# A change to a kernel

A Trainium2 kernel in Tile for eight cores. Each change is traced through the code before it is run; then its result is given, and at the end why.

## The inputs

From the reference program:

~~~python
D_MODEL = 1024
BATCH = 1
SEQ = 4096
DEPTH = 1
D_MIX = D_MODEL
D_ATTN = D_MIX // 2
D_POOL = D_MIX - D_ATTN
HEAD_DIM = 64
N_Q_HEADS = D_ATTN // HEAD_DIM
N_KV_HEADS = 2
Q_PER_KV = N_Q_HEADS // N_KV_HEADS
D_KV = N_KV_HEADS * HEAD_DIM
WINDOW = 128
BLOCK = 128
N_BUCKETS = 32
MAX_DISTANCE = 128
POOL_WINDOWS = (2, 4, 8, 16)
N_POOL_GROUPS = len(POOL_WINDOWS)
POOL_GROUP = D_POOL // N_POOL_GROUPS
D_IN = 2 * D_ATTN + 2 * D_KV + 2 * D_POOL
EPS = 1e-6
NEG = -1e30
kernel_name = "hymba_bidir_swa_pool_hybrid"
_drawn_inputs = setup_float32
def setup_float32(seed: int = 0) -> dict:
    key = jax.random.key(0)
    ks = jax.random.split(key, 10)
    f32 = jnp.float32
    x = jax.random.normal(ks[0], (BATCH, SEQ, D_MODEL), f32)
    pre_norm_g = 1.0 + 0.05 * jax.random.normal(ks[1], (DEPTH, D_MODEL), f32)
    w_in = jax.random.normal(ks[2], (DEPTH, D_MODEL, D_IN), f32) * D_MODEL ** -0.5
    rel_bias = 0.5 * jax.random.normal(ks[3], (N_BUCKETS, N_Q_HEADS), f32)
    attn_sink = 0.5 * jax.random.normal(ks[4], (DEPTH, N_Q_HEADS), f32)
    pool_w = jax.random.normal(ks[5], (DEPTH, N_POOL_GROUPS, POOL_GROUP, POOL_GROUP), f32) * POOL_GROUP ** -0.5
    pool_scale = 1.0 + 0.1 * jax.random.normal(ks[6], (DEPTH, D_POOL), f32)
    w_out = jax.random.normal(ks[7], (DEPTH, D_MIX, D_MODEL), f32) * D_MIX ** -0.5
    post_norm_g = 1.0 + 0.05 * jax.random.normal(ks[8], (DEPTH, D_MODEL), f32)
    return {"x": x, "pre_norm_g": pre_norm_g, "w_in": w_in, "rel_bias": rel_bias,
            "attn_sink": attn_sink, "pool_w": pool_w, "pool_scale": pool_scale,
            "w_out": w_out, "post_norm_g": post_norm_g}
def setup_float32(seed=0):
    import zlib
    import numpy as np
    out = dict(_drawn_inputs(seed))
    spreads = {}
    factors = {'attn_sink': 8.0}
    for name, (base, spread) in spreads.items():
        noise = np.random.default_rng([zlib.crc32(name.encode()), seed]).standard_normal(out[name].shape)
        drawn = base * np.exp(spread * noise) if base else spread * noise
        out[name] = __import__('jax').numpy.asarray(drawn.astype(out[name].dtype))
    for name, factor in factors.items():
        out[name] = (out[name] * factor).astype(out[name].dtype)
    return out
def setup_inputs():
    return {k: jnp.asarray(v).astype(jnp.bfloat16) for k, v in setup_float32(0).items()}
~~~

## The kernel

This version passes the check below.

~~~python
import numpy as np
import ml_dtypes
from concourse import mybir, bass
from concourse.libnrt import logical_to_physical_core_id, PhysicalAddress, get_dma_mask_from_physical
BF = mybir.dt.bfloat16
F32 = mybir.dt.float32
AF = mybir.ActivationFunctionType
OP = mybir.AluOpType
NB = 4
NEG = -1e30
SEQ = 4096
EPS = 1e-6
def input_shard_spec():
    return {"x": (None, ("core_a", "core_b", "hbm"), None)}
def core_of(arm, r):
    phys = logical_to_physical_core_id(arm.logical - arm.logical % 8 + r, arm.node_id_4)
    return PhysicalAddress.from_phys(phys, node_id=arm.node_id_4)
def bucket(rel):
    n = abs(rel)
    r = 16 if rel > 0 else 0
    if n < 8:
        return r + n
    k = 0
    while n * n >= 64 * 2 ** (k + 1):
        k += 1
    return r + min(8 + k, 15)
def bucket_table():
    t = np.zeros((33, 512), np.float32)
    for i in range(512):
        rel = i - 255
        if abs(rel) <= 128:
            t[bucket(rel), i] = 1.0
        else:
            t[32, i] = NEG
    return t.astype(ml_dtypes.bfloat16)
def pool_coef(t, s, w):
    left = w // 2
    right = w - 1 - left
    lo, hi = max(t - left, 0), min(t + right + 1, SEQ)
    c = 1.0 / (hi - lo) if lo <= s < hi else 0.0
    return 0.5 * (c - (1.0 if s == t else 0.0))
def pool_tables():
    ws = (2, 4, 8, 16)
    W = 4 * 16
    mid = np.zeros((128, 4, 144), np.float32)
    for g, w in enumerate(ws):
        base = 1024
        for s in range(128):
            for t in range(128):
                mid[s, g, t] = pool_coef(base + t, base + s, w)
            for t in range(8):
                mid[s, g, 128 + t] = pool_coef(base + t, base - 128 + s, w)
                mid[s, g, 136 + t] = pool_coef(base + 120 + t, base + 128 + s, w)
    per = np.zeros((8, 128, 4, 272), np.float32)
    for c in range(8):
        per[c, :, :, 0:128] = mid[:, :, 0:128]
        per[c, :, :, 128:256] = mid[:, :, 0:128]
        b0, b3 = c * 512, c * 512 + 384
        for g, w in enumerate(ws):
            for s in range(16):
                for t in range(16):
                    if b0 == 0:
                        per[c, s, g, t] = pool_coef(b0 + t, b0 + s, w)
                    if b3 + 128 == SEQ:
                        per[c, 112 + s, g, 128 + 112 + t] = pool_coef(b3 + 112 + t, b3 + 112 + s, w)
            for s in range(64):
                for t in range(8):
                    if b0 > 0:
                        per[c, s, g, 256 + t] = pool_coef(b0 + t, b0 - 64 + s, w)
                    if b3 + 128 < SEQ:
                        per[c, 64 + s, g, 264 + t] = pool_coef(b3 + 120 + t, b3 + 128 + s, w)
    bf = ml_dtypes.bfloat16
    return mid.reshape(128, -1).astype(bf), per.reshape(1024, -1).astype(bf)
def kernel(tc, ins, outs):
    nc = tc.nc
    PE, POOL = mybir.EngineType.PE, mybir.EngineType.Pool
    out = outs[0]
    xv = ins["x"][:].flatten_outer_dims()
    w_in = ins["w_in"][:].flatten_outer_dims().rearrange("(k p) e -> p k e", p=128)
    w_out = ins["w_out"][:].flatten_outer_dims().rearrange("(k p) e -> p k e", p=128)
    cst_np = np.zeros((128, 640), ml_dtypes.bfloat16)
    cst_np[:, 0:128] = np.eye(128)
    cst_np[0:33, 128:640] = bucket_table()
    cst_d = nc.inline_tensor(cst_np, name="cst")
    mid_np, per_np = pool_tables()
    mid_d = nc.inline_tensor(mid_np, name="poolmid")
    per_d = nc.inline_tensor(per_np, name="poolper")
    msk = np.zeros((1024, 2), np.float32)
    msk[0:128, 0] = NEG
    msk[896:1024, 1] = NEG
    msk_d = nc.inline_tensor(msk, name="edgemask")
    fdram = nc.dram_tensor("fbias", (8, 512), BF)
    with tc.tile_pool(name="base", bufs=1) as base, \
            tc.tile_pool(name="psum", bufs=1, space=bass.MemoryType.PSUM) as ps:
        def proj(shape=(128, 512), dt=F32):
            return ps.tile(list(shape), dt, tag="proj", bufs=8, name="proj")
        xo = [base.tile([128, 1024], BF, name=f"x{b}") for b in range(NB)]
        cst = base.tile([128, 640], BF, name="cst")
        gp12 = base.tile([8, 128], BF, name="gp12")
        snk = base.tile([128, 8], BF, name="snk")
        em = base.tile([128, 2], F32, name="em")
        rb = base.tile([33, 8], BF, name="rb")
        mhalf = base.tile([128, 1], F32, name="mhalf")
        nc.gpsimd.memset(mhalf[:], -0.5)
        heps = base.tile([128, 1], F32, name="heps")
        nc.gpsimd.memset(heps[:], EPS)
        warm = base.tile([128, 2], F32, name="warm")
        nc.scalar.activation(warm[:, 0:1], mhalf[:], AF.Exp)
        nc.gpsimd.tensor_tensor(warm[:, 1:2], warm[:, 0:1], mhalf[:], OP.pow)
        def loadx(b):
            nc.sync.dma_start(out=xo[b][:], in_=xv[b * 128:(b + 1) * 128, :])
        loadx(0)
        loadx(1)
        nc.sync.dma_start(out=cst[:], in_=cst_d[:])
        nc.sync.dma_start(out=gp12[:], in_=ins["pre_norm_g"][:].flatten().rearrange("(k p) -> k p", p=128))
        loadx(2)
        loadx(3)
        nc.sync.dma_start(out=rb[0:32, :], in_=ins["rel_bias"][:])
        idn, bt = cst[:, 0:128], cst[0:33, 128:640]
        nc.gpsimd.memset(rb[32:33, :], 1.0)
        KV = base.tile([128, 6, 384], BF, name="KV")
        QT = base.tile([128, 4, NB, 128], BF, name="QT")
        U = [base.tile([128, 512], BF, name=f"U{j}") for j in range(5)]
        sga = base.tile([128, 4, 512], BF, name="sga")
        sgp = base.tile([128, 4, 512], BF, name="sgp")
        aT = base.tile([128, 4, 512], BF, name="aT")
        pT = base.tile([128, 4, 512], BF, name="pT")
        wo = base.tile([128, 8, 1024], BF, name="wo")
        gpo = base.tile([128, 1024], BF, name="gpo")
        bias = [base.tile([128, 8, 384], BF, name=f"bias{i}") for i in range(3)]
        pmid = base.tile([128, 4, 144], BF, name="pmid")
        pper = base.tile([128, 4, 272], BF, name="pper")
        pw = base.tile([128, 4, 128], BF, name="pw")
        pscale = base.tile([128, 4, 128], BF, name="pscale")
        gT = base.tile([128, 8], F32, name="gT")
        snkn = base.tile([128, 8], F32, name="snkn")
        ys = [base.tile([128, 1024], BF, name=f"y{b}") for b in range(3)]
        sbh = [base.tile([128, 388], F32, name=f"sb{h}") for h in range(8)]
        xq = base.tile([128, 4, 256], BF, name="xq")
        gpo4 = base.tile([128, 256], BF, name="gpo4")
        quad = base.tile([128, 128], F32, name="quad")
        qsum = base.tile([128, 32], F32, name="qsum")
        zz = base.tile([128, 512], BF, name="zz")
        syn = base.tile([128, 8, 8], BF, name="syn")
        nc.vector.memset(zz[:], 0.0)
        for j in (0, 5):
            nc.vector.memset(KV[:, j, :], 0.0)
        nc.vector.memset(U[4][:], 0.0)
        with tc.tile_pool(name="win", bufs=1) as wp:
            ep_cm = tc.tile_pool(name="early", bufs=1)
            W = wp.tile([128, 8, 1536], BF, name="W")
            xT = wp.tile([128, 8, 512], BF, name="xT")
            ep = ep_cm.__enter__()
            Wq = ep.tile([128, 8, 768], BF, name="Wq")
            def wcol(k, lo, n):
                return Wq[:, k, lo:lo + n] if lo < 768 else W[:, k, lo - 768:lo - 768 + n]
            def loadw(lo, hi):
                dst = Wq[:, :, lo:hi] if lo < 768 else W[:, :, lo - 768:hi - 768]
                nc.sync.dma_start(out=dst, in_=w_in[:, :, lo:hi])
            loadw(512, 768)
            nc.sync.dma_start(out=snk[:], in_=ins["attn_sink"][:].flatten_outer_dims().broadcast_to([128, 8]))
            loadw(0, 512)
            def inproj(dst, lo):
                for k in range(8):
                    nc.tensor.matmul(dst[:], lhsT=wcol(k, lo, 128), rhs=xT[:, k, :], start=k == 0, stop=k == 7)
            def rows(dst, b, lo, n, ks=(4, 5, 6, 7, 0, 1, 2, 3)):
                for m, k in enumerate(ks):
                    nc.tensor.matmul(dst, lhsT=xT[:, k, b * 128:(b + 1) * 128], rhs=wcol(k, lo, n), start=m == 0, stop=m == 7)
            def silu(dst, p):
                th = base.tile([128, 512], F32, tag="th", bufs=2, name="th")
                nc.scalar.activation(th[:], p[:], AF.Tanh, scale=0.5)
                nc.vector.scalar_tensor_tensor(dst, th[:], 1.0, p[:], OP.add, OP.mult)
            with tc.manual_schedule(engines={PE, POOL, mybir.EngineType.DVE, mybir.EngineType.Activation, mybir.EngineType.SP}):
                wps = ps.tile([128, 512], F32, tag="proj", bufs=8, name="wps")
                for i in range(8):
                    nc.tensor.matmul(wps[:], lhsT=zz[:, 0:128], rhs=zz[:], start=True, stop=True)
                tp0 = proj((128, 8), BF)
                nc.tensor.transpose(tp0[:], gp12[:], cst[0:8, 0:8])
                def spin(n):
                    for i in range(n):
                        nc.tensor.matmul(wps[:], lhsT=zz[:, 0:128], rhs=zz[:], start=True, stop=True)
                def stats(b):
                    m = base.tile([128, 4], F32, tag="ms", bufs=4, name="ms")
                    sq = ep.tile([128, 1024], BF, tag="sqa", bufs=2, name="sqa")
                    if b != 2:
                        nc.scalar.activation(sq[:, 0:512], xo[b][:, 0:512], AF.Square, scale=1.0 / 32, accum_out=m[:, 0:1])
                        nc.vector.tensor_tensor_reduce(sq[:, 512:1024], xo[b][:, 512:1024], xo[b][:, 512:1024], 1.0 / 1024, EPS, OP.mult, OP.add, m[:, 1:2])
                        nc.gpsimd.tensor_tensor(m[:, 2:3], m[:, 0:1], m[:, 1:2], OP.add)
                    else:
                        nc.scalar.activation(sq[:], xo[b][:], AF.Square, scale=1.0 / 32, accum_out=m[:, 0:1])
                        nc.gpsimd.tensor_scalar(m[:, 2:3], m[:, 0:1], EPS, 1.0, OP.add, OP.mult)
                    nc.gpsimd.tensor_tensor(m[:, 3:4], m[:, 2:3], mhalf[:], OP.pow)
                    ms[b] = m
                xss = {}
                def scale(b):
                    xss[b] = ep.tile([128, 1024], BF, tag="xs", bufs=3, name="xs")
                    nc.vector.tensor_scalar(xss[b][:], xo[b][:], ms[b][:, 3:4], None, OP.mult)
                def xpose(b):
                    if b % 2 == 0:
                        tps[b // 2] = [ps.tile([128, 4, 256], BF, tag="proj", bufs=8, name="xtp") for _ in range(2)]
                    tp = tps[b // 2]
                    for k in range(8):
                        nc.tensor.transpose(tp[k // 4][:, k % 4, (b % 2) * 128:(b % 2) * 128 + 128], xss[b][:, k * 128:(k + 1) * 128], idn)
                def evac(pr, ks, eng):
                    for k in ks:
                        dst, src_ = xT[:, k, pr * 256:(pr + 1) * 256], tps[pr][k // 4][:, k % 4, :]
                        if eng == "a":
                            nc.scalar.activation(dst, src_, AF.Copy, scale=gT[:, k:k + 1])
                        else:
                            nc.vector.tensor_scalar(dst, src_, gT[:, k:k + 1], None, OP.mult)
                def vproj(b, p):
                    rows(p[:, (b % 2) * 128:(b % 2) * 128 + 128], b, 640, 128, range(8))
                def vcopy(b, p):
                    nc.vector.tensor_copy(KV[:, b:b + 2, 256:384], p[:, 0:256].rearrange("p (b c) -> p b c", b=2))
                def kproj(pr):
                    p = proj((128, 256))
                    for k in range(8):
                        nc.tensor.matmul(p[:], lhsT=wcol(k, 512, 128), rhs=xT[:, k, pr * 256:(pr + 1) * 256], start=k == 0, stop=k == 7)
                    for kv in range(2):
                        for r in range(2):
                            c = kv * 128
                            dst = KV[64 * r:64 * r + 64, 1 + 2 * pr:3 + 2 * pr, c:c + 128]
                            srcp = p[64 * kv:64 * kv + 64, :].rearrange("p (b c) -> p b c", b=2)
                            if kv == r:
                                nc.vector.tensor_copy(dst, srcp)
                            else:
                                nc.scalar.activation(dst, srcp, AF.Copy)
                tps = {}
                ms = {}
                stats(0)
                stats(1)
                nc.vector.tensor_copy(gT[:], tp0[:])
                scale(0)
                spin(1)
                xpose(0)
                scale(1)
                spin(1)
                xpose(1)
                stats(2)
                fps = proj()
                nc.tensor.matmul(fps[0:8, :], lhsT=rb[:], rhs=bt, start=True, stop=True)
                fsb = base.tile([8, 512], BF, name="fsb")
                stats(3)
                spin(1)
                evac(0, (4, 5, 6, 7), "a")
                evac(0, (0, 1), "d")
                scale(2)
                evac(0, (2, 3), "d")
                xpose(2)
                scale(3)
                nc.scalar.activation(fsb[:], fps[0:8, :], AF.Copy)
                fw = nc.scalar.dma_start(out=fdram[:], in_=fsb[:])
                loadw(768, 1280)
                src = bass.AP(fdram, 0, [[1, 128], [512, 8], [1, 384]])
                fr = nc.sync.dma_start(out=bias[1][:], in_=src)
                tc.add_manual_dep(fr.ins, fw.ins.name, mybir.DependencyInfo(mybir.DependencyClass.Sync, mybir.DependencyReason.DATA), reason="bias table")
                pv0 = proj((128, 256))
                vproj(0, pv0)
                xpose(3)
                vproj(1, pv0)
                evac(1, (0, 1, 2, 3), "d")
                evac(1, (4, 5, 6, 7), "a")
                vcopy(1, pv0)
                kproj(0)
                nc.vector.tensor_scalar(snkn[:], snk[:], -1.0, None, OP.mult)
                pv1 = proj((128, 256))
                vproj(2, pv1)
                vproj(3, pv1)
                vcopy(3, pv1)
                kproj(1)
                for h in range(8):
                    nc.vector.tensor_copy(sbh[h][:, 384:385], snkn[:, h:h + 1])
                nc.vector.tensor_reduce(qsum[:], idn.rearrange("p (g c) -> p c g", g=4), mybir.AxisListType.X, OP.add)
                nc.vector.tensor_copy(quad[:].rearrange("p (g c) -> p g c", g=4), qsum[:].unsqueeze(1).broadcast_to([128, 4, 32]))
                pid = nc.sync.partition_id()
                pid_a = nc.scalar.partition_id()
                loadw(1280, 1792)
                nc.sync.dma_start(out=em[:], in_=msk_d[:][bass.ds(pid * 128, 128), :])
                loadw(1792, 2304)
                nc.sync.dma_start(out=pmid[:], in_=mid_d[:].rearrange("p (g c) -> p g c", g=4))
                nc.sync.dma_start(out=pper[:], in_=per_d[:][bass.ds(pid * 128, 128), :].rearrange("p (g c) -> p g c", g=4))
                nc.sync.dma_start(out=pw[:], in_=ins["pool_w"][:].flatten_outer_dims().rearrange("(g c) d -> c g d", g=4))
                nc.sync.dma_start(out=pscale[:].rearrange("p g d -> p (g d)"), in_=ins["pool_scale"][:].flatten_outer_dims().broadcast_to([128, 512]))
                for g in range(4):
                    nc.sync.dma_start(out=xq[32 * g:32 * g + 32], in_=xv[384:512, g * 256:(g + 1) * 256].rearrange("(c p) d -> p c d", p=32))
                    nc.sync.dma_start(out=gpo4[32 * g:32 * g + 32, :], in_=ins["post_norm_g"][:].flatten_outer_dims()[:, g * 256:(g + 1) * 256].broadcast_to([32, 256]))
                for i in range(2):
                    nc.sync.dma_start(out=wo[:, i * 4:(i + 1) * 4, :], in_=w_out[:, i * 4:(i + 1) * 4, :])
                nc.sync.dma_start(out=gpo[:], in_=ins["post_norm_g"][:].flatten_outer_dims().broadcast_to([128, 1024]))
            halo = [KV[:, 0, :], KV[:, 5, :]]
            def exchange(cc, sem, pairs, acq):
                for arm in tc.SwitchCoreId([POOL], n=128):
                    rank = arm.logical % 8
                    tot = 0
                    for (dr, dst, src_) in pairs:
                        if 0 <= rank + dr < 8:
                            to = core_of(arm, rank + dr)
                            cc.remote_dma(dst, src_, remote_sem=sem, pid=to.pnc, routing_id=to.rid,
                                          dma_engine_mask=get_dma_mask_from_physical(arm.pa.phys, to.phys))
                        if 0 <= rank - dr < 8:
                            fr_ = core_of(arm, rank - dr)
                            tot += get_dma_mask_from_physical(fr_.phys, arm.pa.phys).bit_count()
                    cc.wait_entry_barrier(synchronizes=acq)
                    cc.wait_inc(sem, tot, acquire=acq)
            with tc.collective(replica_groups=[list(range(8))], shared_outs=halo + [U[4][:], syn[:]], sems=3) as cc:
                exchange(cc, cc.sems[0], [(1, KV[:, 0, :], KV[:, 4, :]), (-1, KV[:, 5, :], KV[:, 1, :])], halo)
                with tc.manual_schedule(engines={PE}):
                    def qproj(j):
                        p = proj()
                        inproj(p, j * 128)
                        nc.scalar.activation(QT[:, j, :, ::-1], p[:].rearrange("p (b q) -> p b q", b=4), AF.Copy, scale=0.125)
                    qproj(0)
                    for i, lo in ((0, 0), (2, 256)):
                        nc.gpsimd.tensor_copy(bias[i][:, :, 128 - lo // 2:384 - lo // 2], bias[1][:, :, 128 - lo // 2:384 - lo // 2])
                        nc.gpsimd.tensor_scalar(bias[i][:, :, lo:lo + 128], bias[1][:, :, lo:lo + 128], em[:, i // 2:i // 2 + 1], 0.0, OP.add, OP.add)
                    nc.gpsimd.tensor_tensor(pw[:], pw[:], pscale[:], OP.mult)
                    def ga(j):
                        p = proj()
                        inproj(p, 768 + j * 128)
                        silu(sga[:, j, :], p)
                    def gp(b):
                        p = proj((128, 4, 128))
                        for g in range(4):
                            for k in range(8):
                                nc.tensor.matmul(p[:, g, :], lhsT=wcol(k, 1792 + g * 128, 128), rhs=xT[:, k, b * 128:(b + 1) * 128], start=k == 0, stop=k == 7)
                        th = base.tile([128, 4, 128], F32, tag="th", bufs=2, name="th")
                        nc.scalar.activation(th[:], p[:], AF.Tanh, scale=0.5)
                        nc.vector.scalar_tensor_tensor(sgp[:, :, b * 128:(b + 1) * 128], th[:], 1.0, p[:], OP.add, OP.mult)
                    def uproj(b):
                        p = proj()
                        rows(p[:], b, 1280, 512)
                        nc.scalar.activation(U[b][:], p[:], AF.Copy)
                    order = (1, 2, 0, 3)
                    PTs, Ps, dgs = {}, {}, {}
                    def scores(D):
                        b = order[D // 2]
                        btile = bias[0 if b == 0 else (2 if b == 3 else 1)]
                        ss = []
                        for j in (2 * (D % 2), 2 * (D % 2) + 1):
                            for r in range(2):
                                c = j // 2 * 128
                                s_ = ps.tile([128, 3, 128], F32, tag="proj", bufs=8, name="S")
                                nc.tensor.matmul(s_[:], lhsT=QT[64 * r:64 * r + 64, j, b, :], rhs=KV[64 * r:64 * r + 64, b:b + 3, c:c + 128],
                                                 start=True, stop=True)
                                ss.append((j, r, s_))
                        for p2 in range(2):
                            nm = base.tile([128, 6], F32, tag="nm", bufs=5, name="nm")
                            for j, r, s_ in ss[2 * p2:2 * p2 + 2]:
                                h = 2 * j + r
                                sb = sbh[h]
                                nc.vector.tensor_tensor_reduce(sb[:, 0:384], s_[:].rearrange("p a b -> p (a b)"), btile[:, h, :], -1.0, snkn[:, h:h + 1],
                                                               OP.add, OP.min, nm[:, r:r + 1])
                                P = base.tile([128, 388], BF, tag="P", bufs=8, name="P")
                                nc.scalar.activation(P[:, 0:385], sb[:, 0:385], AF.Exp, bias=nm[:, r:r + 1], scale=-1.0, accum_out=nm[:, 2 + r:3 + r])
                                Ps.setdefault(2 * D + j % 2, []).append(P)
                            nc.vector.reciprocal(nm[:, 4:6], nm[:, 2:4])
                            dg = base.tile([128, 2, 128], BF, tag="dg", bufs=4, name="dg")
                            for r in range(2):
                                nc.vector.tensor_scalar(dg[:, r, :], idn, nm[:, 4 + r:5 + r], 0.5, OP.mult, OP.mult)
                            dgs[2 * D + p2] = dg
                    def transposes(s):
                        b, j = order[s // 4], s % 4
                        if j == 0:
                            PTs[b] = base.tile([128, 3, 8, 128], BF, tag="PT", bufs=2, name="PT")
                        for r in range(2):
                            tps = ps.tile([128, 3, 128], F32, tag="proj", bufs=8, name="tps")
                            for kb in range(3):
                                nc.tensor.matmul(tps[:, kb, :], lhsT=Ps[s][r][:, kb * 128:(kb + 1) * 128], rhs=dgs[s][:, r, :], start=True, stop=True)
                            nc.scalar.activation(PTs[b][:, :, 2 * j + r, :], tps[:], AF.Copy)
                    def pv(b, kvs=(0, 1)):
                        o = proj((128, 4, 128))
                        for kv in kvs:
                            for kb in range(3):
                                for r in range(2):
                                    nc.tensor.matmul(o[64 * r:64 * r + 64, kv * 2:kv * 2 + 2, :],
                                                     lhsT=KV[:, b + kb, 256 + kv * 64:320 + kv * 64],
                                                     rhs=PTs[b][:, kb, kv * 4 + r:kv * 4 + 4:2, :], start=kb == 0, stop=kb == 2)
                        lo, hi = 2 * kvs[0], 2 * kvs[-1] + 2
                        nc.vector.tensor_tensor(aT[:, lo:hi, b * 128:(b + 1) * 128], o[:, lo:hi, ::-1], sga[:, lo:hi, b * 128:(b + 1) * 128], OP.mult)
                    T = transposes
                    qproj(1), qproj(2)
                    scores(0)
                    qproj(3), ga(0)
                    scores(1)
                    ga(1), T(0), ga(2), T(1)
                    scores(2)
                    ga(3), T(2), uproj(3), T(3)
                    scores(3)
                    uproj(0), T(4)
                exchange(cc, cc.sems[1], [(1, U[4][0:64, :], U[3][64:128, :]), (-1, U[4][64:128, :], U[0][0:64, :])], [U[4][:]])
                cc.remote_dma_broadcast_einops(syn[:], zz[:, 0:8], remote_sem=cc.sems[2], repeat="R p f -> S p R f")
                cc.wait_inc(cc.sems[2], 16, acquire=[syn[:]])
            ep_cm.__exit__(None, None, None)
            lp_cm = tc.tile_pool(name="late", bufs=1)
            lp = lp_cm.__enter__()
            stage = lp.tile([128, 7, 1024], BF, name="stage")
            last = lp.tile([128, 4, 8, 256], BF, name="last")
            with tc.manual_schedule(engines={PE}):
                yTs = {}
                def poolA(b):
                    p = proj((128, 4, 128))
                    for g in range(4):
                        prev, nxt = pmid[:, g, 128:136], pmid[:, g, 136:144]
                        terms = [(b, pper[:, g, 0:128] if b == 0 else (pper[:, g, 128:256] if b == 3 else pmid[:, g, 0:128]), 0),
                                 (4, pper[:, g, 256:264], 0) if b == 0 else (b - 1, prev, 0),
                                 (4, pper[:, g, 264:272], 120) if b == 3 else (b + 1, nxt, 120)]
                        for m, (u, tab, c) in enumerate(terms):
                            nc.tensor.matmul(p[:, g, c:c + tab.shape[-1]], lhsT=U[u][:, g * 128:(g + 1) * 128], rhs=tab,
                                             start=g == 0 and m == 0, stop=g == 3 and m == 2)
                    yT = base.tile([128, 4, 128], BF, tag="yT", bufs=2, name="yT")
                    nc.scalar.activation(yT[:], p[:], AF.Copy)
                    yTs[b] = yT
                def poolB(b):
                    p2 = proj((128, 4, 128))
                    for g in range(4):
                        nc.tensor.matmul(p2[:, g, :], lhsT=pw[:, g, :], rhs=yTs[b][:, g, :], start=True, stop=True)
                    nc.vector.tensor_tensor(pT[:, :, b * 128:(b + 1) * 128], p2[:], sgp[:, :, b * 128:(b + 1) * 128], OP.mult)
                uproj(1), T(5), pv(1), T(6), uproj(2), T(7)
                scores(4)
                gp(1), poolA(1), pv(2), T(8), poolB(1), gp(2)
                scores(5)
                poolA(2)
                mxs, sts, ws = {}, {}, {}
                def outmm(b, i, es, stop=False):
                    first = (b, i) not in mxs
                    if first:
                        mxs[b, i] = proj()
                    for n, e in enumerate(es):
                        src_ = aT if e < 4 else pT
                        nc.tensor.matmul(mxs[b, i][:], lhsT=src_[:, e % 4, b * 128:(b + 1) * 128],
                                         rhs=wo[:, e, i * 512:(i + 1) * 512], start=first and n == 0, stop=stop and n == len(es) - 1)
                def outhalf(b, i, es=(4, 5, 6, 7, 0, 1, 2, 3)):
                    outmm(b, i, es, True)
                    if b not in sts:
                        sts[b] = base.tile([128, 6], F32, tag="st", bufs=2, name="st")
                    mx, st = mxs[b, i], sts[b]
                    sq2 = base.tile([128, 512], BF, tag="sq2", bufs=1, name="sq2")
                    nc.scalar.activation(sq2[:], mx[:], AF.Square, scale=1.0 / 32, accum_out=st[:, i:i + 1])
                    w = ws[b, i] = base.tile([128, 512], F32, tag="w", bufs=2, name="w")
                    nc.vector.tensor_tensor(w[:], mx[:], gpo[:, i * 512:(i + 1) * 512], OP.mult)
                    if i == 0:
                        return
                    nc.gpsimd.tensor_scalar(st[:, 2:3], st[:, 0:1], EPS, st[:, 1:2], OP.add, OP.add)
                    nc.gpsimd.tensor_tensor(st[:, 3:4], st[:, 2:3], mhalf[:], OP.pow)
                    t = base.tile([128, 512], BF, tag="t", bufs=2, name="t")
                    nc.gpsimd.tensor_tensor(t[:], ws[b, 1][:], st[:, 3:4].broadcast_to([128, 512]), OP.mult)
                    nc.vector.scalar_tensor_tensor(ys[b][:, 0:512], ws[b, 0][:], st[:, 3:4], xo[b][:, 0:512], OP.mult, OP.add)
                    nc.gpsimd.tensor_tensor(ys[b][:, 512:1024], t[:], xo[b][:, 512:1024], OP.add)
                outhalf(1, 0), poolB(2), T(9), outhalf(1, 1), gp(0), T(10)
                scores(6)
                outhalf(2, 0), poolA(0), T(11), outhalf(2, 1), poolB(0), pv(0), outmm(0, 0, (4, 5, 6, 7))
                scores(7)
                outmm(0, 1, (4, 5, 6, 7)), outhalf(0, 0, (0, 1, 2, 3)), T(12), outhalf(0, 1, (0, 1, 2, 3)), T(13), poolA(3)
                gp(3), pv(3, (0,)), T(14), T(15), poolB(3)
            ACT = mybir.EngineType.Activation
            with tc.manual_schedule(engines={PE, ACT}):
                ors, rt = {}, {}
                def outrow(c, es, first=False, last_=False):
                    if first:
                        ors[c] = proj((128, 256))
                    for n, e in enumerate(es):
                        src_ = aT if e < 4 else pT
                        for g in range(4):
                            nc.tensor.matmul(ors[c][32 * g:32 * g + 32, :], lhsT=src_[:, e % 4, 384 + 32 * c:416 + 32 * c],
                                             rhs=wo[:, e, g * 256:(g + 1) * 256], start=first and n == 0, stop=last_ and n == len(es) - 1,
                                             tile_position=(0, 32 * g))
                def rowsq(c):
                    sts[3, c] = base.tile([128, 6], F32, tag="sr", bufs=4, name="sr")
                    ws[3, c] = base.tile([128, 256], F32, tag="wr", bufs=4, name="wr")
                    st, o = sts[3, c], ors[c]
                    sq2 = base.tile([128, 256], BF, tag="sqr", bufs=2, name="sqr")
                    nc.scalar.activation(sq2[:], o[:], AF.Square, scale=1.0 / 32, accum_out=st[:, 0:1])
                    nc.vector.tensor_tensor(ws[3, c][:], o[:], gpo4[:], OP.mult)
                def rowy(c):
                    st = sts[3, c]
                    tot = proj((128, 1))
                    nc.tensor.matmul(tot[:], lhsT=quad[:], rhs=st[:, 0:1], start=True, stop=True)
                    rt[c] = nc.scalar.activation(st[:, 3:4], tot[:], AF.Sqrt, bias=heps[:])
                    nc.vector.reciprocal(st[:, 4:5], st[:, 3:4])
                    nc.vector.scalar_tensor_tensor(last[:, c, 0, :], ws[3, c][:], st[:, 4:5], xq[:, c, :], OP.mult, OP.add)
                nc.scalar.activation(warm[:, 0:1], PTs[3][:, 2, 7, 0:1], AF.Sqrt, bias=heps[:])
                for c in range(4):
                    outrow(c, (0, 1), True)
                pv(3, (1,))
                outrow(0, (4, 5, 6, 7)), outrow(1, (4, 5, 6, 7)), outrow(0, (2, 3), False, True), rowsq(0)
                outrow(1, (2, 3), False, True), rowsq(1), outrow(2, (4, 5, 6, 7)), rowy(0), outrow(2, (2, 3), False, True), rowsq(2)
                rowy(1), outrow(3, (4, 5, 6, 7, 2, 3), False, True), rowsq(3), rowy(2), rowy(3)
            with tc.tile_pool(name="hop", bufs=1, space=bass.MemoryType.DRAM) as hp:
                ov = out[:].flatten_outer_dims().rearrange("(r b p) d -> p r b d", r=8, p=128)
                is0, is0a = pid == 0, pid_a == 0
                hop = hp.tile([7, 2, 128, 1024], BF, name="hop")
                hopv = hop[:].rearrange("r b p d -> p r b d")
                o32 = out[:].flatten_outer_dims().rearrange("(r t p) d -> p r t d", r=8, p=32)
                pieces = []
                for view, b in ((hopv[:, :, 0, :], 1), (hopv[:, :, 1, :], 2), (stage[:], 0)):
                    for c in (0, 512):
                        pieces.append((view[:, :, c:c + 512], ys[b][:, c:c + 512], ov[:, :, b, c:c + 512]))
                for c in range(4):
                    pieces.append((last[:, c, 1:8, :], last[:, c, 0, :], None))
                with tc.collective(replica_groups=[list(range(8))], shared_outs=[hop[:], stage[:], last[:, :, 1:8, :]], sems=len(pieces) + 1) as cc:
                    sent = cc.sems[len(pieces)]
                    for n, (view, src_, _) in enumerate(pieces):
                        sem = cc.sems[n]
                        for arm in tc.SwitchCoreId([POOL], n=128):
                            rank = arm.logical % 8
                            pa0 = core_of(arm, 0)
                            if rank:
                                mask = get_dma_mask_from_physical(arm.pa.phys, pa0.phys)
                                cc.remote_dma(view[:, rank - 1], src_, remote_sem=sem, local_sem=sent,
                                              pid=pa0.pnc, routing_id=pa0.rid, dma_engine_mask=mask)
                                if n == len(pieces) - 1:
                                    cc.wait_inc(sent, len(pieces) * mask.bit_count(), acquire_for_writing=[pc[1] for pc in pieces], block_collective=True)
                            else:
                                cc.wait_entry_barrier(synchronizes=[view])
                                tot = sum(get_dma_mask_from_physical(core_of(arm, r).phys, pa0.phys).bit_count() for r in range(1, 8))
                                cc.wait_inc(sem, tot, acquire=[view])
                with tc.manual_schedule(engines={ACT, mybir.EngineType.SP}):
                    for n, (view, src_, dst) in enumerate(pieces):
                        if n < 6:
                            nc.sync.dma_start(out=dst[:, 0], in_=src_, cond=is0)
                            nc.sync.dma_start(out=dst[:, 1:8], in_=view, cond=is0)
                            continue
                        c = n - 6
                        for g in (0, 2, 1, 3):
                            eng, cond = (nc.sync, is0) if g < 2 else (nc.scalar, is0a)
                            d = eng.dma_start(out=o32[:, :, 12 + c, g * 256:(g + 1) * 256], in_=last[32 * g:32 * g + 32, c], cond=cond)
                            tc.add_manual_dep(d.ins, rt[3].ins.name, mybir.DependencyInfo(mybir.DependencyClass.NoSync, mybir.DependencyReason.DATA), reason="order")
            lp_cm.__exit__(None, None, None)
~~~

## The check

Each version is built for the chip and then run in the instruction-level simulator with its race detector on. The run must end, and the outputs must be finite and agree with the reference within bounds. A version can fail by a data race, a semaphore race, a deadlock, NaN or inf, wrong values, a read of memory that it has not written, or a refusal by the build. The simulator fills memory that was never written with NaN and refuses most reads of bytes that still belong to an earlier tile. Tile gives a tile its slot at its first write; tiles of one tag take their slots in the order in which the code first writes them, while other ready work may be reordered; a deadlock over slots is found when the kernel is built.

## Change 1, to the kernel above

~~~diff
--- before.py
+++ after.py
@@ -148,15 +148,20 @@
         nc.vector.memset(U[4][:], 0.0)
         with tc.tile_pool(name="win", bufs=1) as wp:
             ep_cm = tc.tile_pool(name="early", bufs=1)
-            W = wp.tile([128, 8, 1536], BF, name="W")
             xT = wp.tile([128, 8, 512], BF, name="xT")
+            Wp = wp.tile([128, 8, 512], BF, name="Wp")
             ep = ep_cm.__enter__()
             Wq = ep.tile([128, 8, 768], BF, name="Wq")
+            Wu = ep.tile([128, 8, 1024], BF, name="Wu")
+            wparts = ((0, 768, Wq), (768, 1792, Wu), (1792, 2304, Wp))
+            def wpart(lo):
+                return next((w, lo - a) for a, b, w in wparts if a <= lo < b)
             def wcol(k, lo, n):
-                return Wq[:, k, lo:lo + n] if lo < 768 else W[:, k, lo - 768:lo - 768 + n]
+                w, c = wpart(lo)
+                return w[:, k, c:c + n]
             def loadw(lo, hi):
-                dst = Wq[:, :, lo:hi] if lo < 768 else W[:, :, lo - 768:hi - 768]
-                nc.sync.dma_start(out=dst, in_=w_in[:, :, lo:hi])
+                w, c = wpart(lo)
+                nc.sync.dma_start(out=w[:, :, c:c + hi - lo], in_=w_in[:, :, lo:hi])
             loadw(512, 768)
             nc.sync.dma_start(out=snk[:], in_=ins["attn_sink"][:].flatten_outer_dims().broadcast_to([128, 8]))
             loadw(0, 512)
@@ -390,11 +395,6 @@
                 exchange(cc, cc.sems[1], [(1, U[4][0:64, :], U[3][64:128, :]), (-1, U[4][64:128, :], U[0][0:64, :])], [U[4][:]])
                 cc.remote_dma_broadcast_einops(syn[:], zz[:, 0:8], remote_sem=cc.sems[2], repeat="R p f -> S p R f")
                 cc.wait_inc(cc.sems[2], 16, acquire=[syn[:]])
-            ep_cm.__exit__(None, None, None)
-            lp_cm = tc.tile_pool(name="late", bufs=1)
-            lp = lp_cm.__enter__()
-            stage = lp.tile([128, 7, 1024], BF, name="stage")
-            last = lp.tile([128, 4, 8, 256], BF, name="last")
             with tc.manual_schedule(engines={PE}):
                 yTs = {}
                 def poolA(b):
@@ -416,6 +416,11 @@
                         nc.tensor.matmul(p2[:, g, :], lhsT=pw[:, g, :], rhs=yTs[b][:, g, :], start=True, stop=True)
                     nc.vector.tensor_tensor(pT[:, :, b * 128:(b + 1) * 128], p2[:], sgp[:, :, b * 128:(b + 1) * 128], OP.mult)
                 uproj(1), T(5), pv(1), T(6), uproj(2), T(7)
+                ep_cm.__exit__(None, None, None)
+                lp_cm = tc.tile_pool(name="late", bufs=1)
+                lp = lp_cm.__enter__()
+                stage = lp.tile([128, 7, 3, 1024], BF, name="stage")
+                last = lp.tile([128, 4, 8, 256], BF, name="last")
                 scores(4)
                 gp(1), poolA(1), pv(2), T(8), poolB(1), gp(2)
                 scores(5)
@@ -488,16 +493,14 @@
             with tc.tile_pool(name="hop", bufs=1, space=bass.MemoryType.DRAM) as hp:
                 ov = out[:].flatten_outer_dims().rearrange("(r b p) d -> p r b d", r=8, p=128)
                 is0, is0a = pid == 0, pid_a == 0
-                hop = hp.tile([7, 2, 128, 1024], BF, name="hop")
-                hopv = hop[:].rearrange("r b p d -> p r b d")
                 o32 = out[:].flatten_outer_dims().rearrange("(r t p) d -> p r t d", r=8, p=32)
                 pieces = []
-                for view, b in ((hopv[:, :, 0, :], 1), (hopv[:, :, 1, :], 2), (stage[:], 0)):
+                for view, b in ((stage[:, :, 0, :], 1), (stage[:, :, 1, :], 2), (stage[:, :, 2, :], 0)):
                     for c in (0, 512):
                         pieces.append((view[:, :, c:c + 512], ys[b][:, c:c + 512], ov[:, :, b, c:c + 512]))
                 for c in range(4):
                     pieces.append((last[:, c, 1:8, :], last[:, c, 0, :], None))
-                with tc.collective(replica_groups=[list(range(8))], shared_outs=[hop[:], stage[:], last[:, :, 1:8, :]], sems=len(pieces) + 1) as cc:
+                with tc.collective(replica_groups=[list(range(8))], shared_outs=[stage[:], last[:, :, 1:8, :]], sems=len(pieces) + 1) as cc:
                     sent = cc.sems[len(pieces)]
                     for n, (view, src_, _) in enumerate(pieces):
                         sem = cc.sems[n]
~~~

### Trace

1. The diff, hunk by hunk.
- Hunk 1: `W` [128, 8, 1536] leaves pool `win`. `Wp` [128, 8, 512] joins `win`, and `Wu` [128, 8, 1024] joins `early`. `wcol` and `loadw` now go through `wparts`.
- Hunk 2: the exit of `early`, the opening of `late`, `stage` and `last` leave their place after the first collective.
- Hunk 3: the same lines come back after `uproj(1), T(5), pv(1), T(6), uproj(2), T(7)`, and `stage` becomes [128, 7, 3, 1024].
- Hunk 4: the DRAM tile `hop` and `hopv` go. The first six pieces all view `stage`, and `shared_outs` loses `hop[:]`.

2. Does each column still land in and come from the right tile?
- `loadw(512, 768)` gives `Wq`, c = 512, to 768. `loadw(0, 512)` gives `Wq`, c = 0.
- `loadw(768, 1280)` gives `Wu`, c = 0, to 512. `loadw(1280, 1792)` gives `Wu`, c = 512, to 1024.
- `loadw(1792, 2304)` gives `Wp`, c = 0, to 512. No load straddles a boundary.
- Reads: `kproj` at 512 and `vproj` at 640 use `Wq`, as does `qproj` at j * 128. `ga(3)` starts at 768 + 384 = 1152, so `Wu` 384:512. `uproj` at 1280 with n = 512 uses `Wu` 512:1024. `gp` with g = 3 starts at 2176, so `Wp` 384:512.
- Every read has its writer under the same name, so the split closes on `wparts`.

3. Are there reads of `early` tiles after the moved exit?
- `ga` runs for j = 0..3 inside the first collective, and `qproj` likewise.
- `uproj(3)` and `uproj(0)` come before the exit. `uproj(1)` and `uproj(2)` stand on the line directly above it.
- The later weight reads are `gp(1)`, `gp(2)`, `gp(0)` and `gp(3)`, all from `Wp`, and `xT`. Both of those live in `win`, which stays open.
- The `sqa` and `xs` users are in the first schedule block. No read through a closed pool remains.

4. Do the piece shapes agree?
- `stage[:, :, 0, :]` is [128, 7, 1024]; with `c:c + 512` it is [128, 7, 512].
- `view[:, rank - 1]` is [128, 512], equal to `ys[1][:, 0:512]`. For rank 1 the index is 0, for rank 4 it is 3, for rank 7 it is 6.
- `dst[:, 1:8]` is [128, 7, 512], equal to the view.
- The three b slots hold blocks 1, 2 and 0, matching `ov[:, :, b, ...]`.
- Dim 0 stays the partition, as the Trainium skill's SBUF page demands of operands. The shapes close.

5. Could a remote write land in `stage` before rank 0 is done with the `Wq`/`Wu` bytes there?
- The arm for rank 0 runs `cc.wait_entry_barrier(synchronizes=[view])`, and `stage[:]` is in `shared_outs`. That names the region the barrier protects, and `uproj(2)` is the last reader to release it.
- The semaphores `cc.sems[0..9]` and `sent` (index 10) keep their counts: `len(pieces)` is still 6 + 4 = 10, and `sems=len(pieces) + 1` is 11.
- The increments per piece come from the same masks, so the waits are unaffected.

6. Is there a cycle over the slots? `stage` needs `early` freed. That needs `uproj(2)`, which needs weights, `xT` and PSUM tag `proj`. None of these waits on the second collective. `last` is first written by `rowy`, much later. No cycle shows.

7. Space. The growth is not small: `late` goes from 14336 + 16384 = 30720 bytes per partition to 43008 + 16384 = 59392. `win` goes from 24576 + 8192 = 32768 to 8192 + 8192 = 16384. The net growth in the late phase is 28672 − 16384 = 12288 bytes, so the total must be formed.

8. Pool `base`, named tiles, in bytes per partition.
- `xo` 8192, `cst` 1280, `gp12` 256, six tiny tiles about 192 with padding: 9920.
- `KV` 4608, `QT` 4096, `U` 5120: 23744.
- `sga`, `sgp`, `aT`, `pT` 16384: 40128. `wo` 16384: 56512. `gpo` 2048: 58560.
- `bias` 3 * 6144 = 18432: 76992. `pmid` 1152, `pper` 2176, `pw` 1024, `pscale` 1024: 82368.
- `gT`, `snkn` 64: 82432. `ys` 6144: 88576. `sbh` 8 * 1552 = 12416: 100992.
- `xq` 2048, `gpo4` 512, `quad` 512, `qsum` 128, `zz` 1024, `syn` 128: 105344.

9. Pool `base`, tags with their `bufs`.
- `th` 4096, `ms` 64, `fsb` 1024, `nm` 120: 110648.
- `P` 8 * 776 = 6208, `dg` 2048, `PT` 2 * 6144 = 12288: 131192.
- `yT` 2048, `st` 48, `sq2` 1024, `w` 4096, `t` 2048: 140456.
- `sr` 96, `wr` 4096, `sqr` 1024: 145672. Padding of small and odd tiles adds a few hundred bytes, so about 146000.

10. The phases.
- Early phase, old: 145672 + 32768 + (12288 + 4096 + 6144 = 22528) = 200968. New: 145672 + 16384 + 38912 = 200968, unchanged.
- Late phase, old: 145672 + 32768 + 30720 = 209160.
- Late phase, new: 145672 + 16384 + 59392 = 221448.

11. What is the limit? The Trainium skill's SBUF page gives 224 KiB active per partition on trn2, less 16 KiB for DMA-descriptor scratch, so about 208 KiB = 212992 bytes. The old late phase fits with 3832 bytes to spare. The new one exceeds the limit by 221448 − 212992 = 8456 bytes even without padding.

12. Can the excess be an artefact of counting?
- `win` closes only after the whole tail, so `xT` and `Wp` stay held while `late` is open. `base` is open throughout, and its tags keep their slots.
- Removing `hop` saves DRAM only.
- The one escape would be that the scratch is not reserved: 229376 bytes would hold 221448. The printed code has no `nc.gpsimd.dma_start`, but no line gives the scratch back.

13. Weighing. The dataflow of the new version holds: columns, shapes, semaphores and the barrier all close, and no race or hang appears. What remains is the late pool, about 8.3 KiB over the usable SBUF. It is met at slot allocation, before any simulation, on every schedule. The forecast is that the build refuses the kernel for lack of SBUF space; the doubt is whether the 16 KiB scratch is really withheld here.

Verdict before the run: the build refuses it (chance of passing: 25 in 100).

### Result

The version was refused by the build.

~~~text
ValueError: Not enough space for pool "late" with 58 kb per partition, max_allocated=0 in MemoryType.SB. There was 49.125 kb per partition left
Pool allocated at kernel.py:481
~~~

## Trying a fix

Step 11 already found this fault. The message's 58 kb is step 7's 59392 bytes for `late`, and 49.125 kb were left, so 8.875 kb are missing. `last` takes 16 kb, which `xT` and `Wp` in `win` can supply after `gp(3)`.

~~~diff
--- before.py
+++ after.py
@@ -149,6 +149,6 @@
         with tc.tile_pool(name="win", bufs=1) as wp:
             ep_cm = tc.tile_pool(name="early", bufs=1)
-            xT = wp.tile([128, 8, 512], BF, name="xT")
-            Wp = wp.tile([128, 8, 512], BF, name="Wp")
+            xT = wp.tile([128, 8, 512], BF, tag="xT", bufs=1, name="xT")
+            Wp = wp.tile([128, 8, 512], BF, tag="Wp", bufs=1, name="Wp")
             ep = ep_cm.__enter__()
             Wq = ep.tile([128, 8, 768], BF, name="Wq")
@@ -421,5 +421,4 @@
                 lp = lp_cm.__enter__()
                 stage = lp.tile([128, 7, 3, 1024], BF, name="stage")
-                last = lp.tile([128, 4, 8, 256], BF, name="last")
                 scores(4)
                 gp(1), poolA(1), pv(2), T(8), poolB(1), gp(2)
@@ -461,4 +460,5 @@
             with tc.manual_schedule(engines={PE, ACT}):
                 ors, rt = {}, {}
+                last = [wp.tile([128, 2, 8, 256], BF, tag=tg, bufs=1, name=f"last{tg}") for tg in ("xT", "Wp")]
                 def outrow(c, es, first=False, last_=False):
                     if first:
@@ -483,5 +483,5 @@
                     rt[c] = nc.scalar.activation(st[:, 3:4], tot[:], AF.Sqrt, bias=heps[:])
                     nc.vector.reciprocal(st[:, 4:5], st[:, 3:4])
-                    nc.vector.scalar_tensor_tensor(last[:, c, 0, :], ws[3, c][:], st[:, 4:5], xq[:, c, :], OP.mult, OP.add)
+                    nc.vector.scalar_tensor_tensor(last[c // 2][:, c % 2, 0, :], ws[3, c][:], st[:, 4:5], xq[:, c, :], OP.mult, OP.add)
                 nc.scalar.activation(warm[:, 0:1], PTs[3][:, 2, 7, 0:1], AF.Sqrt, bias=heps[:])
                 for c in range(4):
@@ -500,6 +500,6 @@
                         pieces.append((view[:, :, c:c + 512], ys[b][:, c:c + 512], ov[:, :, b, c:c + 512]))
                 for c in range(4):
-                    pieces.append((last[:, c, 1:8, :], last[:, c, 0, :], None))
-                with tc.collective(replica_groups=[list(range(8))], shared_outs=[stage[:], last[:, :, 1:8, :]], sems=len(pieces) + 1) as cc:
+                    pieces.append((last[c // 2][:, c % 2, 1:8, :], last[c // 2][:, c % 2, 0, :], None))
+                with tc.collective(replica_groups=[list(range(8))], shared_outs=[stage[:]] + [l[:, :, 1:8, :] for l in last], sems=len(pieces) + 1) as cc:
                     sent = cc.sems[len(pieces)]
                     for n, (view, src_, _) in enumerate(pieces):
@@ -527,5 +527,5 @@
                         for g in (0, 2, 1, 3):
                             eng, cond = (nc.sync, is0) if g < 2 else (nc.scalar, is0a)
-                            d = eng.dma_start(out=o32[:, :, 12 + c, g * 256:(g + 1) * 256], in_=last[32 * g:32 * g + 32, c], cond=cond)
+                            d = eng.dma_start(out=o32[:, :, 12 + c, g * 256:(g + 1) * 256], in_=last[c // 2][32 * g:32 * g + 32, c % 2], cond=cond)
                             tc.add_manual_dep(d.ins, rt[3].ins.name, mybir.DependencyInfo(mybir.DependencyClass.NoSync, mybir.DependencyReason.DATA), reason="order")
             lp_cm.__exit__(None, None, None)
~~~

`late` now holds only `stage`, 42 kb against 49.125 kb. Each half of `last` is 8192 bytes, exactly the slot of `xT` or `Wp`, whose last readers in `gp(3)` precede `rowy(0)`, so no slot cycle arises. The remaining risks are the remote writes into reused slots, the now empty pool `hop`, and a fault in the moved `stage` that the space error hid. The space arithmetic is firm, so passing is likelier than not. Chance of passing: 77 in 100.

The patched version passed the check.

The run confirms the space arithmetic and that the check accepts `last` in the slots of `xT` and `Wp`; the patched version was not run on a chip. The patch cures the fault and keeps all three blocks staged in SBUF. It gives up the freedom to write `last` before `gp(3)` is done, which each core's own `rowy` calls, placed after `gp(3)`, did not use; the peers' remote writes into core 0's `last` must now wait for its `gp(3)` as well. The `hop` pool is now empty and could be removed. No run tested a hunk alone.

## Why change 1 failed

A pool must fit in what the pools still open leave: that rule comes from the message, and the 208 KiB that is usable is the Trainium skill's SBUF figure. In the passing kernel, `win` was 16384 bytes larger and so left 50304 − 16384 = 33920 bytes for a `late` of 30720. Moving `Wu` to `early` freed 16384 bytes of that phase, but `stage` grew by 28672.

On a chip. The build refuses this version, so no program exists and nothing reaches a chip.

The trace in hindsight. The forecast was right. Steps 7 to 11 decided it: the late phase was summed in bytes against 212992.

Step 11 is false in "3832 bytes to spare": the message's figure gives 33920 − 30720 = 3200. Its 8456 was marked as without padding; the real excess is 9088, which is 632 more.

Step 13 is false in "met at slot allocation": the message refuses the whole pool. Its "about 8.3 KiB" repeats the unpadded 8456 as the excess; the real 9088 bytes are 8.875 KiB.

Step 12's doubt about the scratch is settled. With 229376 bytes usable, `base` would have to hold 162688, against the 145672 counted in step 9; with about 208 KiB it holds about 146,200, and rounding each tile up to 32 bytes per partition explains 472 of the 632 bytes by which step 11's 8456 fell short. That step is right that `xT` and `Wp` stay held while `late` is open, but their slots can be reused by tag after `gp(3)`, as the patched version does.

To carry over. When a change enlarges an SBUF pool, for instance by moving receive buffers into it from DRAM, add up that pool and every pool still open around it in bytes, with padding, against the roughly 208 KiB usable per partition; the space freed by moving another tile, together with the room that was already spare, must cover the whole growth.
